# A change to a kernel

A Trainium2 kernel in raw Bass. Each change is traced through the code before it is run; then its result is given, and at the end why.

## The inputs

From the reference program:

~~~python
D_MODEL = 1024
BATCH = 1
SEQ = 256
DEPTH = 1
DEC_BATCH = 8
DEC_SEQ = 8
PAST_LEN = 2048
PAGE_SIZE = 128
N_META = 16
D_MIX = D_MODEL
C_A = D_MIX // 2
HEAD_A = 64
H_A = C_A // HEAD_A
C_B = D_MIX - C_A
CONV_W = 31
D_DECAY_LORA = 64
D_AAA_LORA = 64
D_GATE_LORA = 128
SHIFT_COLS = 3 * C_A + D_DECAY_LORA + D_AAA_LORA + D_GATE_LORA
IN_COLS = SHIFT_COLS + 2 * C_B
N_EXPERTS = 32
TOP_K = 4
D_FF = D_MODEL
SWIGLU_LIMIT = 7.0
SWIGLU_ALPHA = 1.702
MOE_BLOCK = 128
RMS_EPS = 1e-5
LN_EPS = 1e-5
GN_EPS = 64e-5
kernel_name = "rwkv7_conformer_conv_moe_hybrid_step"
~~~

The reference program's inputs, by name, type and shape:

~~~text
x_prompt: float32 [1, 256, 1024]
x_sample: float32 [8, 8, 1024]
state_wkv: float32 [1, 8, 8, 64, 64]
state_shift: float32 [1, 8, 1792]
state_conv: float32 [1, 8, 30, 512]
meta_tokens: float32 [16, 1024]
norm_mix: float32 [1, 1024]
w_in: float32 [1, 1024, 2816]
tshift_mu: float32 [1, 1792]
decay_w0: float32 [1, 512]
decay_w2: float32 [1, 64, 512]
iclr_a0: float32 [1, 512]
iclr_a2: float32 [1, 64, 512]
gate_g2: float32 [1, 128, 512]
k_k: float32 [1, 512]
k_a: float32 [1, 512]
r_k: float32 [1, 8, 64]
lnx_w: float32 [1, 512]
lnx_b: float32 [1, 512]
glu_b: float32 [1, 1024]
dw_weight: float32 [1, 31, 512]
dw_bias: float32 [1, 512]
conv_ln_w: float32 [1, 512]
conv_ln_b: float32 [1, 512]
w_out: float32 [1, 1024, 1024]
norm_ffn: float32 [1, 1024]
w_router: float32 [1, 1024, 32]
b_router: float32 [1, 32]
w_gate: float32 [1, 32, 1024, 1024]
b_gate: float32 [1, 32, 1024]
w_up: float32 [1, 32, 1024, 1024]
b_up: float32 [1, 32, 1024]
w_down: float32 [1, 32, 1024, 1024]
b_down: float32 [1, 32, 1024]
norm_final: float32 [1024]
~~~

## The kernel

This version passes the check below. Parts that the changes do not touch are left out, as marked.

~~~python
from contextlib import ExitStack
import concourse.bass as bass
from concourse import mybir
ALU = mybir.AluOpType
ACT = mybir.ActivationFunctionType
AX = mybir.AxisListType
F32 = mybir.dt.float32
BF16 = mybir.dt.bfloat16
I32 = mybir.dt.int32
U32 = mybir.dt.uint32
P = 128
DM = 1024
KC = DM // P
META, SEQ = 16, 256
NPR = META + SEQ
NSEQ, SL = 8, 8
NSA = NSEQ * SL
NT = NPR + NSA
TILES = [(0, 128), (128, 128), (256, NT - 256)]
CA, CB = 512, 512
NH, HD = 8, 64
NPAIR = NH // 2
# ... lines 23 to 36 left out
C = 64
# ... lines 38 to 42 left out
CHUNKS = [0, 64, 128, 192, 256, NPR]
LEVELS = [6, 6, 6, 6, 4, 3]
EXTP = HIST + NPR
EXTS = HIST + SL
def build(nc, a):
    ctx = ExitStack()
    with ctx:
# ... lines 50 to 62 left out
        arena = ctx.enter_context(nc.sbuf_tensor("arena", [P, arena_words], F32))
        cursor = [0]
        def shaped(v, *shape):
            if len(shape) == 2:
                return v.rearrange("p (a b) -> p a b", b=shape[1])
            if len(shape) == 3:
                return v.rearrange("p (a b c) -> p a b c", b=shape[1], c=shape[2])
            return v
        def take(*shape, dt=F32):
            n = 1
            for d in shape:
                n *= d
            words = (n + 1) // 2 if dt == BF16 else n
            v = arena[:, cursor[0]:cursor[0] + words]
            cursor[0] += words
            assert cursor[0] <= arena_words, (cursor[0], arena_words)
            if dt != F32:
                v = v.bitcast(dt)
            return shaped(v, *shape)
        def b3(ap, n):
            return ap.unsqueeze(2).broadcast_to([ap.shape[0], ap.shape[1], n])
        def b2(ap, n):
            return ap.unsqueeze(1).broadcast_to([ap.shape[0], n, ap.shape[1]])
        ident = take(P)
        ones = take(P)
# ... lines 88 to 94 stand in the diff
        rowf = take(1)
        tribf = take(P, dt=BF16)
        onesbf = take(P, dt=BF16)
        vecA = take(80)
        vecW = take(CW * 4)
        vecS = take(NSEQ * NBA)
# ... lines 101 to 110 left out
        Zc = take(NPAIR, HD)
        ZBD = take(NPAIR, P)
        mixer_start = cursor[0]
        rT, kT, vT, ldT, kkT, bT, gT, bonT, yT, zT = [take(4, NT) for _ in range(10)]
        zsBD = take(NSEQ * NPAIR, P)
# ... lines 116 to 125 left out
        def load_unit(sp, t):
            if t >= RING:
                sp.wait_ge(unit_used, t - RING + 1)
            if t < UNITS_IN:
                n = IN_ORDER[t]
                src = a["w_in"][0].rearrange("(c p) n -> p c n", p=P)[:, :, n * 256:(n + 1) * 256]
                sp.dma_start(slot(t, 256), src).then_inc(unit_landed[t % RING], 16)
            else:
                u = OUT_ORDER[t - UNITS_IN]
                src = a["w_out"][0].rearrange("(c p) n -> p c n", p=P)[:, 2 * u:2 * u + 2, :]
                sp.dma_start(slot(t, DM), src).then_inc(unit_landed[t % RING], 16)
        def wait_unit(eng, t):
            eng.wait_ge(unit_landed[t % RING], 16 * (t // RING + 1))
        def diag(ap, i):
            return ap[64 * i:64 * i + 64, :, 64 * i:64 * i + 64]
        def half(ap, i):
            return ap[64 * i:64 * i + 64]
        def chain(eng, s):
            n = [0]
            def link(ins):
                n[0] += 1
                ins.then_inc(s, 1)
                eng.wait_ge(s, n[0])
# ... lines 149 to 166 left out
        icol, irow, ixor, itmp, rowm = [yi[:, P * i:P * i + P].bitcast(I32) for i in range(5)]
# ... lines 168 to 236 left out
        with nc.Block() as block:
            @block.sync
            def _(sp):
# ... lines 240 to 302 left out
            def _(act):
# ... lines 304 to 335 left out
                for n, cb in enumerate(order):
                    wait_proj(act, n)
                    src = bank[:, n % 4, 0:NT]
# ... lines 339 to 386 left out
                nc.scalar.copy(csT[0:NSA, :], bank[0:NSA, 2, :]).then_inc(cout_copied, 1)
                for g in range(8):
                    act.wait_ge(s0_turned, g + 1)
                    src = shaped(bank[0:64, g % 2, :], 4, P)
                    for i in range(2):
                        nc.scalar.copy(zsBD[64 * i:64 * i + 64, 4 * g:4 * g + 4, 64 * i:64 * i + 64],
                                       src[:, :, 64 * i:64 * i + 64]).then_inc(s0_read, 1)
            @block.tensor
            def _(pe):
# ... lines 396 to 399 left out
                nc.tensor.transpose(bank[:, 7, 2 * P:2 * P + NSEQ * NBA], vrow[0:NSEQ * NBA, 2, :],
                                    ident[0:NSEQ * NBA, 0:NSEQ * NBA]).then_inc(rows_turned, 1)
# ... lines 402 to 449 left out
                nc.tensor.transpose(bank[0:NBA * (1 + NSEQ), 0, 0:P], lastc[:, :], ident).then_inc(last_turned, 1)
# ... lines 451 to 470 left out
            @block.vector
            def _(dve):
                link = chain(dve, dve_step)
                V = nc.vector
                dve.wait_ge(iota_done, 2)
# ... lines 476 to 482 stand in the diff
                V.tensor_copy(rowf, irow[:, 0:1])
                V.tensor_copy(slot_iota, icol[:, 0:C])
                V.tensor_copy(exp_iota, icol[:, 0:NE])
                link(V.tensor_scalar(rowm, irow, 63, None, ALU.bitwise_and))
                link(V.tensor_scalar(itmp, ixor, 63, None, ALU.bitwise_and))
                for l in range(7):
# ... lines 489 to 497 stand in the diff
                V.tensor_tensor(strict[:, 1, :], strict[:, 0, :], geq[:, 3, :], ALU.mult)
                V.tensor_tensor(incl[:, 1, :], incl[:, 0, :], geq[:, 3, :], ALU.mult)
                link(V.tensor_scalar(itmp, rowm, 3, None, ALU.logical_shift_right))
                link(V.tensor_tensor(seqrow, itmp[:, 0:NSEQ], icol[:, 0:NSEQ], ALU.is_equal))
                dve.wait_ge(x_in, 16 * 5)
# ... lines 503 to 545 left out
                for i, cb in enumerate(a_order):
                    b = i % 2
                    dst = [rT, kT, vT][cb // 4][:, cb % 4, :] if cb < 12 else lor_in[:, cb - 12, :]
# ... lines 549 to 559 left out
                for j in range(4):
                    last = V.tensor_scalar(kkT[:, j, :], kT[:, j, :], vecA[:, V_KK + j:V_KK + j + 1], None, ALU.mult)
# ... lines 562 to 570 left out
                for j in range(4):
                    last = V.tensor_scalar(tmpA[:, j, :], bT[:, j, :], vecA[:, V_KA + j:V_KA + j + 1],
# ... lines 573 to 576 left out
                for j in range(4):
                    last = V.scalar_tensor_tensor(tmpA[:, j, :], rT[:, j, :], vecA[:, V_RK + j:V_RK + j + 1],
                                                  kT[:, j, :], ALU.mult, ALU.mult)
                last.then_inc(rk_ready, 1)
                for j in range(4):
                    dve.wait_ge(rk_sum, j + 1)
                    V.tensor_tensor(bonT[:, j, :], bank[:, 4 + j, 0:NT], vT[:, j, :], ALU.mult)
        next_stage()
        cursor[0] = mixer_end
        bufs = []
# ... lines 587 to 596 stand in the diff
            b["BtBD"] = take(NPAIR, P)
# ... lines 598 to 615 stand in the diff
        Ux = shaped(flat[:, 2048:4096], NPAIR, 512)
        zso = shaped(flat[:, 4096:6144], NPAIR, 512)
        szb = bufs[1]["BtBD"]
# ... lines 619 to 638 stand in the diff
                return bank[:, 4 * q + i, :]
            with nc.Block() as block:
                @block.gpsimd
                def _(pool):
# ... lines 643 to 649 stand in the diff
                        pool.wait_ge(S["zeroed"], 1)
                    for q, c in enumerate(pair):
                        b, ts = bufs[q], CHUNKS[c]
                        for i in range(2):
                            last = T.tensor_copy(diag(b["VBD"], i), half(vT, i)[:, :, ts:ts + C])
                        last.then_inc(S["vbd_ready"], 1)
                    for q, c in enumerate(pair):
                        b, ts = bufs[q], CHUNKS[c]
                        pool.wait_ge(S["eml_ready"], c + 1)
                        for i in range(2):
                            last = T.tensor_tensor(diag(b["BtBD"], i), half(bT, i)[:, :, ts:ts + C],
                                                   half(b["emL"], i), ALU.mult)
                        last.then_inc(S["btbd_ready"], 1)
                        pool.wait_ge(S["q_ready"], c + 1)
                        for i in range(2):
                            last = T.tensor_copy(diag(b["KqBD"], i), half(b["KqR"][:, :, 0, :], i))
                        last.then_inc(S["kqbd_ready"], 1)
                    for q, c in enumerate(pair):
                        b = bufs[q]
                        pool.wait_ge(S["vtok_ready"], c + 1)
# ... lines 670 to 695 stand in the diff
                    for q, c in enumerate(pair):
                        b = bufs[q]
                        act.wait_ge(S["ld_turned"], c + 1)
                        A.copy(b["LDtok"].rearrange("p j c -> p (j c)")[0:C, :], bk(q, 0)[0:C, :])\
                            .then_inc(S["ldtok_ready"], 1)
                        act.wait_ge(S["cum_done"], c + 1)
                        A.copy(b["Lc"], shaped(bk(q, 1)[:, 0:NPAIR * C], NPAIR, C)).then_inc(S["lc_ready"], 1)
                        act.wait_ge(S["lc_ready"], c + 1)
                        A.activation(b["emL"], b["Lc"], ACT.Exp, scale=-1.0).then_inc(S["eml_ready"], 1)
                        A.activation(b["eL"], b["Lc"], ACT.Exp).then_inc(S["el_ready"], 1)
                        act.wait_ge(S["lx_ready"], c + 1)
                        A.activation(b["eLx"], b["Lx"], ACT.Exp).then_inc(S["elx_ready"], 1)
                    for q, c in enumerate(pair):
                        b = bufs[q]
                        act.wait_ge(S["v_turned"], c + 1)
                        A.copy(b["Vtok"].rearrange("p j c -> p (j c)"), bk(q, 0)).then_inc(S["vtok_ready"], 1)
                        act.wait_ge(S["k_turned"], c + 1)
# ... lines 713 to 737 stand in the diff
                        if c == 5:
                            act.wait_ge(S["sz_done"], 1)
                            A.copy(szb.rearrange("p j c -> p (j c)"), bk(q, 3)).then_inc(S["sz_read"], 1)
                            act.wait_ge(S["szt_turned"], 1)
                            src = shaped(bk(q, 0)[0:C, :], NPAIR, P)
                            for i in range(2):
# ... lines 744 to 756 stand in the diff
                    M = nc.tensor
                    for q, c in enumerate(pair):
                        b, ts = bufs[q], CHUNKS[c]
                        for j in range(NPAIR):
                            mm = M.transpose(bk(q, 0)[0:C, j * P:j * P + P], ldT[:, j, ts:ts + C], ident)
                        mm.then_inc(S["ld_turned"], 1)
                    for q, c in enumerate(pair):
# ... lines 764 to 768 left out
                        mm.then_inc(S["cum_done"], 1)
# ... lines 770 to 773 left out
                    for q, c in enumerate(pair):
# ... lines 775 to 779 left out
                        pe.wait_ge(S["btbd_ready"], c + 1)
# ... lines 781 to 783 left out
                    for q, c in enumerate(pair):
# ... lines 785 to 787 left out
                        for j in range(NPAIR):
                            mm = M.matmul(bk(q, 1)[:, j * P:j * P + P], b["KtBD"][:, j, :],
                                          b["KqR"][:, j, :, :], start=True, stop=True)
                        mm.then_inc(S["sk_done"], 1)
                        pe.wait_ge(S["ktok_ready"], c + 1)
                        for j in range(NPAIR):
                            mm = M.matmul(bk(q, 2)[:, j * P:j * P + P], b["BtBD"][:, j, :],
                                          b["KqR"][:, j, :, :], start=True, stop=True)
# ... lines 796 to 912 stand in the diff
                    dve.wait_ge(S["zeroed"], 1)
                    for q, c in enumerate(pair):
                        b, ts = bufs[q], CHUNKS[c]
                        dve.wait_ge(S["lc_ready"], c + 1)
                        V.tensor_tensor(b["Lx"], b["Lc"], ldT[:, :, ts:ts + C], ALU.subtract)\
                            .then_inc(S["lx_ready"], 1)
                        dve.wait_ge(S["eml_ready"], c + 1)
                        for i in range(2):
                            last = V.tensor_tensor(diag(b["KtBD"], i), half(kT, i)[:, :, ts:ts + C],
                                                   half(b["emL"], i), ALU.mult)
                        last.then_inc(S["ktbd_ready"], 1)
                        dve.wait_ge(S["elx_ready"], c + 1)
                        V.tensor_tensor(b["KqR"][:, :, 0, :], kkT[:, :, ts:ts + C], b["eLx"], ALU.mult)\
                            .then_inc(S["q_ready"], 1)
                        V.tensor_tensor(b["KqR"][:, :, 1, :], rT[:, :, ts:ts + C], b["eL"], ALU.mult)\
# ... lines 928 to 930 left out
                        V.tensor_scalar(b["Btok"].rearrange("p j c -> p (j c)"), bk(q, 3), own, None, ALU.mult)\
                            .then_inc(S["btok_ready"], 1)
                    for q, c in enumerate(pair):
                        b, w = bufs[q], int(c == 5)
                        dve.wait_ge(S["sk_done"], c + 1)
                        dve.wait_ge(S["v_turned"], c + 1)
                        src = shaped(bk(q, 1), NPAIR, P)
                        for i in range(2):
                            V.tensor_tensor(diag(b["AkT"], i), half(src[:, :, 0:C], i),
                                            b2(half(strict[:, w, :], i), NPAIR), ALU.mult)
# ... lines 941 to 965 stand in the diff
                        if c < 5:
                            V.tensor_copy(b["Wc"], shaped(bk(q, 0)[:, 0:NPAIR * C], NPAIR, C))\
                                .then_inc(S["wc_ready"], 1)
                            dve.wait_ge(S["z_done"], c + 1)
# ... lines 970 to 980 stand in the diff
                                            ALU.add).then_inc(S["wc_ready"], 1)
                            dve.wait_ge(S["un_ready"], 6)
                            for j in range(NPAIR):
                                V.tensor_tensor(shaped(Ux[:, j, :], NSEQ, HD), b2(b["Un"][:, j, :], NSEQ),
                                                b3(seqrow, HD), ALU.mult).then_inc(S["ux_ready"], 1)
                            dve.wait_ge(S["y_done"], 6)
                            V.tensor_tensor(yT[:, :, NPR:NT], shaped(bk(q, 1)[:, 0:NPAIR * C], NPAIR, C),
                                            szb[:, :, C:P], ALU.add).then_inc(S["sy_read"], 1)
                            zs = zsBD.rearrange("p (s j) v -> p s j v", j=NPAIR)
                            for j, bi in enumerate((0, 3, 2, 1)):
                                dve.wait_ge(S["zs_done"], j + 1)
                                zn = shaped(zso[:, j, :], NSEQ, HD)
                                for i in range(2):
                                    last = V.tensor_tensor(
                                        half(zn, i), half(shaped(bk(q, bi), NSEQ, HD), i),
                                        zs[64 * i:64 * i + 64, :, j, 64 * i:64 * i + 64], ALU.add)
                                last.then_inc(S["state_sum"], 1)
                                dve.wait_ge(S["state_sum"], 6 + j)
                                V.tensor_tensor(zn, zn, b3(b["eL"][:, j, SL - 1:C:SL], HD), ALU.mult)\
                                    .then_inc(S["zso_ready"], 1)
# ... lines 1001 to 1077 left out
        def load_expert_unit(sp, it, n, experts):
            w, h, u = UNITS[n]
            src = (down_src if w == "w_down" else gate_src)(a[w], experts[h], u)
# ... lines 1081 to 1091 left out
        with nc.Block() as block:
            @block.sync
            def _(sp):
# ... lines 1095 to 1133 left out
            def _(pool):
# ... lines 1135 to 1493 left out
                    V.tensor_scalar(t1, bank[:, 0, :], LIMIT, None, ALU.min).then_inc(F["t1_ready"], 1)
# ... lines 1495 to 1565 left out
~~~

## The check

Each version is built for the chip and then run in the instruction-level simulator with its race detector on. The run must end, and the outputs must be finite and agree with the reference within bounds. A version can fail by a data race, a semaphore race, a deadlock, NaN or inf, wrong values, a read of memory that it has not written, or a refusal by the build. The simulator fills memory that was never written with NaN and refuses most reads of bytes that still belong to an earlier tile.

## Change 1, to the kernel above

~~~diff
--- before.py
+++ after.py
@@ -88,7 +88,7 @@
         headones = take(P)
         strict = take(2, C)
         incl = take(2, C)
-        level0 = take(P)
+        identc = take(C)
         level = take(6, C)
         seqrow = take(NSEQ)
         row16 = take(2)
@@ -476,7 +476,6 @@
                 link(V.tensor_tensor(ixor, icol, irow, ALU.bitwise_xor))
                 V.tensor_scalar(ident, ixor, 0.0, None, ALU.is_equal)
                 V.tensor_scalar(headones, ixor, 64.0, None, ALU.is_lt)
-                V.tensor_scalar(level0, ixor, 1.0, None, ALU.is_equal)
                 link(V.memset(ones, 1.0))
                 V.memset(onesbf, 1.0).then_inc(consts_done, 1)
                 V.tensor_tensor(tribf, irow, icol, ALU.is_lt)
@@ -489,9 +488,11 @@
                     last = V.tensor_scalar(geq[:, l, :], itmp[:, 0:C], float(2 ** l), None, ALU.is_ge)
                 V.tensor_tensor(strict[:, 0, :], rowm[:, 0:C], icol[:, 0:C], ALU.is_lt)
                 V.tensor_tensor(incl[:, 0, :], rowm[:, 0:C], icol[:, 0:C], ALU.is_le)
+                V.tensor_tensor(identc, rowm[:, 0:C], icol[:, 0:C], ALU.is_equal)
                 V.tensor_scalar(row16[:, 0:1], rowm[:, 0:1], 16.0, None, ALU.is_lt)
                 link(V.memset(row16[:, 1:2], 1.0))
                 link(V.tensor_tensor(level[:, :, :], geq[:, 0:6, :], geq[:, 1:7, :], ALU.subtract))
+                link(V.tensor_tensor(level[:, :, :], level[:, :, :], b2(strict[:, 0, :], 6), ALU.mult))
                 link(V.tensor_scalar(itmp, irow, NE - 1, None, ALU.bitwise_and))
                 V.tensor_tensor(expert_row, itmp[:, 0:NE], icol[:, 0:NE], ALU.is_equal)
                 link(V.tensor_scalar(geq[:, 3, :], geq[:, 3, :], -1.0, 1.0, ALU.mult, ALU.add))
@@ -587,10 +588,10 @@
         for q in range(2):
             b = {}
             b["X"] = take(NPAIR, P)
-            b["T"] = take(NPAIR, C)
-            b["Yc"] = take(NPAIR, C)
+            b["A"] = take(NPAIR, C)
+            b["n"] = [take(NPAIR, C) for _ in range(2)]
             b["tmp"] = take(NPAIR, C)
-            b["Wc"] = take(NPAIR, C)
+            b["nraw"] = take(NPAIR, C)
             b["eL"] = take(NPAIR, C)
             b["KqR"] = take(NPAIR, 2, C)
             b["KtBD"] = take(NPAIR, P)
@@ -598,18 +599,18 @@
             b["KqBD"] = take(NPAIR, P)
             b["AkT"] = take(NPAIR, P)
             b["M1T"] = take(NPAIR, C)
-            b["AbT"] = take(NPAIR, P)
             b["M2T"] = take(NPAIR, C)
             b["Ktok"] = take(NPAIR, P)
             b["Btok"] = take(NPAIR, P)
             b["Vtok"] = take(NPAIR, P)
             b["Vc"] = take(NPAIR, C)
             b["Un"] = take(NPAIR, C)
-            b["LDtok"] = b["X"]
-            b["Lc"], b["Lx"] = b["T"], b["Yc"]
-            b["emL"], b["eLx"] = b["tmp"], b["Wc"]
+            b["LDtok"] = b["Btok"]
+            b["Lc"], b["Lx"] = b["A"], b["n"][1]
+            b["emL"], b["eLx"], b["Wc"] = b["tmp"], b["n"][0], b["n"][0]
             b["VBD"] = b["AkT"]
-            b["UnBD"] = b["KtBD"]
+            b["AT"] = b["UnBD"] = b["KtBD"]
+            b["E"] = b["BtBD"]
             bufs.append(b)
         flat = arena[:, mixer_start:mixer_start + 6 * 4 * NT]
         Vx = shaped(flat[:, 0:2048], NPAIR, 512)
@@ -619,20 +620,24 @@
         names = ["zeroed", "ld_turned", "ldtok_ready", "cum_done", "lc_ready", "lx_ready", "el_ready", "eml_ready",
                  "elx_ready", "ktbd_ready", "btbd_ready", "vbd_ready", "q_ready", "kqr_ready", "kqbd_ready",
                  "k_turned", "b_turned", "v_turned", "ktok_ready", "btok_ready", "vtok_ready", "vc_ready",
-                 "sk_done", "sb_done", "sk_read", "sb_read", "x1_ready", "x1_turned", "t1_ready",
-                 "nt_done", "yc_ready", "tnt_done", "t_ready", "t_turned", "x_ready",
-                 "w_done", "wc_ready", "u_done", "un_ready", "unbd_ready", "z_done", "z_ready", "zbd_ready",
+                 "sk_done", "sb_done", "sk_read", "sb_read", "n0_ready", "n0_turned", "nraw_ready", "a0_ready",
+                 "at0_ready", "nl_ready", "an_done", "e_ready", "atn_done", "at_ready", "an2_done", "a_ready",
+                 "x_ready",
+                 "w_done", "wc_ready", "u_done", "un_ready", "unbd_ready", "z_done", "z_ready", "zbd_used",
+                 "zbd_ready",
                  "y_done", "y_read", "sz_done", "sz_read", "szt_turned", "szt_ready",
-                 "vx_ready", "ux_ready", "zs_done", "zso_ready", "scan_step", "pick_ready", "state_sum", "sy_read"]
+                 "vx_ready", "ux_ready", "zs_done", "zso_ready", "state_sum", "sy_read"]
         S = {n: lsem("scan_" + n) for n in names}
         groups = [(0, 1), (2, 3), (4, 5)]
         plan = {g: [(l, q) for l in range(1, 6) for q in range(2) if l < LEVELS[groups[g][q]]] for g in range(3)}
-        number, final, n = {}, {}, 0
+        number, inner, whole = {}, {}, {}
         for g in range(3):
             for l, q in plan[g]:
-                number[(g, l, q)] = n
-                n += 1
-                final[groups[g][q]] = n
+                number[(g, l, q)] = len(number)
+                if l < LEVELS[groups[g][q]] - 1:
+                    inner[(g, l, q)] = len(inner)
+                else:
+                    whole[groups[g][q]] = len(whole) + 1
         def scan_block(g):
             pair = groups[g]
             def bk(q, i):
@@ -643,7 +648,7 @@
                     T = nc.gpsimd
                     if g == 0:
                         for q in range(2):
-                            for nm in ("KtBD", "BtBD", "KqBD", "AkT", "AbT"):
+                            for nm in ("X", "KtBD", "BtBD", "KqBD", "AkT"):
                                 T.memset(bufs[q][nm][:, :, :], 0.0)
                         T.memset(Zc[:, :, :], 0.0)
                         T.memset(ZBD[:, :, :], 0.0).then_inc(S["zeroed"], 1)
@@ -670,26 +675,20 @@
                         for i in range(2):
                             last = T.tensor_copy(half(b["Vc"], i), diag(b["Vtok"], i))
                         last.then_inc(S["vc_ready"], 1)
-                    for q, c in enumerate(pair):
-                        b = bufs[q]
-                        if c == 5:
-                            pool.wait_ge(S["vc_ready"], 6)
-                            pool.wait_ge(S["kqbd_ready"], 6)
-                            pool.wait_ge(S["zbd_ready"], 5)
-                            for j in range(NPAIR):
-                                T.tensor_tensor(shaped(Vx[:, j, :], NSEQ, HD), b2(b["Vc"][:, j, :], NSEQ),
-                                                b3(seqrow, HD), ALU.mult).then_inc(S["vx_ready"], 1)
-                            pool.wait_ge(S["vx_ready"], NPAIR)
-                        pool.wait_ge(S["un_ready"], c + 1)
-                        for i in range(2):
-                            last = T.tensor_copy(diag(b["UnBD"], i), half(b["Un"], i))
-                        last.then_inc(S["unbd_ready"], 1)
-                        if c < 5:
-                            pool.wait_ge(S["z_ready"], c + 1)
-                            pool.wait_ge(S["y_done"], c + 1)
-                            for i in range(2):
-                                last = T.tensor_copy(diag(ZBD, i), half(Zc, i))
-                            last.then_inc(S["zbd_ready"], 1)
+                    for l, q in plan[g]:
+                        b, m = bufs[q], number[(g, l, q)]
+                        if l == 1:
+                            pool.wait_ge(S["nraw_ready"], pair[q] + 1)
+                            pool.wait_ge(S["vc_ready"], pair[1] + 1)
+                        if l >= 3:
+                            pool.wait_ge(S["an_done"], number[(g, l - 2, q)] + 1)
+                        T.tensor_tensor(b["n"][l % 2], b["nraw"], b2(level[:, l, :], NPAIR), ALU.mult)\
+                            .then_inc(S["nl_ready"], 1)
+                    if pair[1] == 5:
+                        b = bufs[1]
+                        for j in range(NPAIR):
+                            T.tensor_tensor(shaped(Vx[:, j, :], NSEQ, HD), b2(b["Vc"][:, j, :], NSEQ),
+                                            b3(seqrow, HD), ALU.mult).then_inc(S["vx_ready"], 1)
                 @block.scalar
                 def _(act):
                     A = nc.scalar
@@ -713,25 +712,20 @@
                         own = row16[:, 0:1] if c == 4 else row16[:, 1:2]
                         A.activation(b["Ktok"].rearrange("p j c -> p (j c)"), bk(q, 2), ACT.Identity, scale=own)\
                             .then_inc(S["ktok_ready"], 1)
-                    for q, c in enumerate(pair):
-                        b = bufs[q]
-                        act.wait_ge(S["x1_turned"], c + 1)
-                        src = shaped(bk(q, 3), NPAIR, P)
-                        for i in range(2):
-                            last = A.copy(half(b["T"], i), diag(src, i))
-                        last.then_inc(S["t1_ready"], 1)
-                    for l in range(1, 6):
-                        qs = [q for q in range(2) if l < LEVELS[pair[q]]]
-                        for q in qs:
-                            b, m = bufs[q], number[(g, l, q)]
-                            act.wait_ge(S["nt_done"], m + 1)
-                            A.copy(b["Yc"], shaped(bk(q, 0)[:, 0:NPAIR * C], NPAIR, C)).then_inc(S["yc_ready"], 1)
-                        for q in qs:
-                            b, m = bufs[q], number[(g, l, q)]
-                            act.wait_ge(S["t_turned"], m + 1)
+                    for l, q in plan[g]:
+                        b, m = bufs[q], number[(g, l, q)]
+                        if (g, l, q) in inner:
+                            act.wait_ge(S["atn_done"], inner[(g, l, q)] + 1)
                             src = shaped(bk(q, 2)[0:C, :], NPAIR, P)
                             for i in range(2):
-                                last = A.copy(diag(b["X"], i), src[:, :, 64 * i:64 * i + 64])
+                                last = A.copy(diag(b["AT"], i), src[:, :, 64 * i:64 * i + 64])
+                            last.then_inc(S["at_ready"], 1)
+                            act.wait_ge(S["an2_done"], m + 1)
+                            A.copy(b["A"], shaped(bk(q, 1)[:, 0:NPAIR * C], NPAIR, C)).then_inc(S["a_ready"], 1)
+                        else:
+                            act.wait_ge(S["an2_done"], m + 1)
+                            for i in range(2):
+                                last = A.copy(diag(b["X"], i), half(shaped(bk(q, 1)[:, 0:NPAIR * C], NPAIR, C), i))
                             last.then_inc(S["x_ready"], 1)
                     for q, c in enumerate(pair):
                         b, ts = bufs[q], CHUNKS[c]
@@ -744,13 +738,17 @@
                                 last = A.copy(half(b["tmp"], i), src[:, :, 64 * i:64 * i + 64])
                             last.then_inc(S["szt_ready"], 1)
                         act.wait_ge(S["u_done"], c + 1)
-                        A.activation(b["Un"], shaped(bk(q, 2 if c == 5 else 1)[:, 0:NPAIR * C], NPAIR, C),
-                                     ACT.Identity, scale=-1.0).then_inc(S["un_ready"], 1)
-                        if c < 5:
-                            n_own = min(C, NPR - ts)
-                            act.wait_ge(S["y_done"], c + 1)
-                            A.copy(yT[:, :, ts:ts + n_own],
-                                   shaped(bk(q, 3)[:, 0:NPAIR * C], NPAIR, C)[:, :, 0:n_own])\
+                        u = shaped(bk(q, 2 if c == 5 else 1)[:, 0:NPAIR * C], NPAIR, C)
+                        A.activation(b["Un"], u, ACT.Identity, scale=-1.0).then_inc(S["un_ready"], 1)
+                        for i in range(2):
+                            last = A.activation(diag(b["UnBD"], i), half(u, i), ACT.Identity, scale=-1.0)
+                        last.then_inc(S["unbd_ready"], 1)
+                        done = ([(q - 1, c - 1)] if q == 1 and c - 1 < 5 else []) + ([(q, c)] if q == 1 and c < 5 else [])
+                        for yq, yc in done:
+                            n_own = min(C, NPR - CHUNKS[yc])
+                            act.wait_ge(S["y_done"], yc + 1)
+                            A.copy(yT[:, :, CHUNKS[yc]:CHUNKS[yc] + n_own],
+                                   shaped(bk(yq, 3)[:, 0:NPAIR * C], NPAIR, C)[:, :, 0:n_own])\
                                 .then_inc(S["y_read"], 1)
                 @block.tensor
                 def _(pe):
@@ -796,117 +794,134 @@
                         mm.then_inc(S["sb_done"], 1)
                     for q, c in enumerate(pair):
                         b = bufs[q]
-                        pe.wait_ge(S["x1_ready"], c + 1)
+                        pe.wait_ge(S["n0_ready"], c + 1)
                         pe.wait_ge(S["btok_ready"], c + 1)
                         for j in range(NPAIR):
-                            mm = M.transpose(bk(q, 3)[:, j * P:j * P + P], b["X"][:, j, :], ident)
-                        mm.then_inc(S["x1_turned"], 1)
+                            mm = M.transpose(bk(q, 3)[0:C, j * P:j * P + P], b["tmp"][:, j, :], ident)
+                        mm.then_inc(S["n0_turned"], 1)
                     for l in range(1, 6):
                         qs = [q for q in range(2) if l < LEVELS[pair[q]]]
                         for q in qs:
                             b, m = bufs[q], number[(g, l, q)]
+                            pe.wait_ge(S["nl_ready"], m + 1)
                             if l == 1:
-                                pe.wait_ge(S["t1_ready"], pair[q] + 1)
+                                pe.wait_ge(S["at0_ready"], pair[q] + 1)
                                 pe.wait_ge(S["vtok_ready"], pair[q] + 1)
+                            else:
+                                pe.wait_ge(S["at_ready"], inner[(g, l - 1, q)] + 1)
+                            for j in range(NPAIR):
+                                mm = M.matmul(bk(q, 0)[0:C, j * P:j * P + P], b["n"][l % 2][:, j, :],
+                                              b["AT"][:, j, :], start=True, stop=True)
+                            mm.then_inc(S["an_done"], 1)
+                        for q in qs:
+                            b, m = bufs[q], number[(g, l, q)]
+                            pe.wait_ge(S["e_ready"], m + 1)
+                            if l == 1:
+                                pe.wait_ge(S["a0_ready"], pair[q] + 1)
                                 pe.wait_ge(S["sb_read"], pair[q] + 1)
                                 pe.wait_ge(S["sk_read"], pair[q] + 1)
+                            else:
+                                pe.wait_ge(S["a_ready"], inner[(g, l - 1, q)] + 1)
+                            if (g, l, q) in inner:
+                                for j in range(NPAIR):
+                                    mm = M.matmul(bk(q, 2)[0:C, j * P:j * P + P], b["A"][:, j, :],
+                                                  b["E"][:, j, :], start=True, stop=True)
+                                mm.then_inc(S["atn_done"], 1)
                             for j in range(NPAIR):
-                                mm = M.matmul(bk(q, 0)[:, j * C:j * C + C], b["AbT"][:, j, :], b["T"][:, j, :],
+                                mm = M.matmul(bk(q, 1)[:, j * C:j * C + C], b["E"][:, j, :], b["A"][:, j, :],
                                               start=True, stop=True)
-                            mm.then_inc(S["nt_done"], 1)
-                        for q in qs:
-                            b, m = bufs[q], number[(g, l, q)]
-                            pe.wait_ge(S["yc_ready"], m + 1)
-                            if l > 1:
-                                pe.wait_ge(S["x_ready"], number[(g, l - 1, q)] + 1)
-                            for j in range(NPAIR):
-                                mm = M.matmul(bk(q, 1)[:, j * C:j * C + C], b["X"][:, j, :], b["Yc"][:, j, :],
-                                              start=True, stop=True)
-                            mm.then_inc(S["tnt_done"], 1)
-                        for q in qs:
-                            b, m = bufs[q], number[(g, l, q)]
-                            pe.wait_ge(S["t_ready"], m + 1)
-                            for j in range(NPAIR):
-                                mm = M.transpose(bk(q, 2)[0:C, j * P:j * P + P], b["T"][:, j, :], ident)
-                            mm.then_inc(S["t_turned"], 1)
-                    for q, c in enumerate(pair):
+                            mm.then_inc(S["an2_done"], 1)
+                    def y_part(q, lhs, rhs, start, stop):
+                        for j in range(NPAIR):
+                            mm = M.matmul(bk(q, 3)[:, j * C:j * C + C], lhs[:, j, :], rhs[:, j, :],
+                                          start=(start and j == 0), stop=(stop and j == NPAIR - 1))
+                        return mm
+                    def finish_y(q, c):
+                        pe.wait_ge(S["unbd_ready"], c + 1)
+                        y_part(q, bufs[q]["UnBD"], bufs[q]["M2T"], start=False, stop=True).then_inc(S["y_done"], 1)
+                    prompt = [(q, c) for q, c in enumerate(pair) if c < 5]
+                    for q, c in prompt:
+                        b = bufs[q]
+                        pe.wait_ge(S["vc_ready"], c + 1)
+                        if (g, LEVELS[c] - 2, q) in inner:
+                            pe.wait_ge(S["at_ready"], inner[(g, LEVELS[c] - 2, q)] + 1)
+                        for j in range(NPAIR):
+                            M.matmul(bk(q, 0)[:, j * C:j * C + C], b["AkT"][:, j, :], b["Vc"][:, j, :],
+                                     start=(j == 0), stop=False)
+                        for j in range(NPAIR):
+                            M.matmul(bk(q, 2)[:, j * C:j * C + C], b["Ktok"][:, j, :], b["Vc"][:, j, :],
+                                     start=(j == 0), stop=False)
+                    for q, c in prompt:
                         b = bufs[q]
                         pe.wait_ge(S["kqbd_ready"], c + 1)
-                        pe.wait_ge(S["vc_ready"], c + 1)
-                        pe.wait_ge(S["sk_read"], c + 1)
-                        if c < 5:
-                            if c == 0:
-                                pe.wait_ge(S["zeroed"], 1)
-                            else:
-                                pe.wait_ge(S["z_ready"], c)
-                            for j in range(NPAIR):
-                                M.matmul(bk(q, 0)[:, j * C:j * C + C], b["KqBD"][:, j, :], Zc[:, j, :],
-                                         start=True, stop=False)
-                                mm = M.matmul(bk(q, 0)[:, j * C:j * C + C], b["AkT"][:, j, :], b["Vc"][:, j, :],
-                                              start=False, stop=True)
-                            mm.then_inc(S["w_done"], 1)
-                            pe.wait_ge(S["x_ready"], final[c])
-                            pe.wait_ge(S["wc_ready"], c + 1)
-                            for j in range(NPAIR):
-                                mm = M.matmul(bk(q, 1)[:, j * C:j * C + C], b["X"][:, j, :], b["Wc"][:, j, :],
-                                              start=True, stop=True)
-                            mm.then_inc(S["u_done"], 1)
-                            pe.wait_ge(S["btok_ready"], c + 1)
-                            pe.wait_ge(S["un_ready"], c + 1)
-                            for j in range(NPAIR):
-                                M.matmul(bk(q, 2)[:, j * C:j * C + C], b["Ktok"][:, j, :], b["Vc"][:, j, :],
-                                         start=True, stop=False)
-                                mm = M.matmul(bk(q, 2)[:, j * C:j * C + C], b["Btok"][:, j, :], b["Un"][:, j, :],
-                                              start=False, stop=True)
-                            mm.then_inc(S["z_done"], 1)
-                            pe.wait_ge(S["unbd_ready"], c + 1)
-                            if c > 0:
-                                pe.wait_ge(S["zbd_ready"], c)
-                            for j in range(NPAIR):
-                                o = bk(q, 3)[:, j * C:j * C + C]
-                                M.matmul(o, ZBD[:, j, :], b["KqR"][:, j, 1, :], start=True, stop=False)
-                                M.matmul(o, b["Vtok"][:, j, :], b["M1T"][:, j, :], start=False, stop=False)
-                                mm = M.matmul(o, b["UnBD"][:, j, :], b["M2T"][:, j, :], start=False, stop=True)
-                            mm.then_inc(S["y_done"], 1)
+                        if c == 0:
+                            pe.wait_ge(S["zeroed"], 1)
                         else:
-                            o = shaped(bk(q, 3), NPAIR * 2, C)
-                            for j in range(NPAIR):
-                                for s in range(NSEQ):
-                                    mm = M.matmul(o[:, 2 * j:2 * j + 2, SL * s:SL * s + SL],
-                                                  zsBD[:, NPAIR * s + j, :],
-                                                  b["KqR"][:, j, :, SL * s:SL * s + SL], start=True, stop=True)
-                            mm.then_inc(S["sz_done"], 1)
-                            pe.wait_ge(S["x_ready"], final[c])
-                            for j in range(NPAIR):
-                                mm = M.matmul(bk(q, 1)[:, j * C:j * C + C], b["AkT"][:, j, :], b["Vc"][:, j, :],
-                                              start=True, stop=True)
-                            mm.then_inc(S["w_done"], 1)
-                            pe.wait_ge(S["sz_read"], 1)
-                            for j in range(NPAIR):
-                                mm = M.transpose(bk(q, 0)[0:C, j * P:j * P + P], szb[:, j, 0:C], ident)
-                            mm.then_inc(S["szt_turned"], 1)
-                            pe.wait_ge(S["wc_ready"], c + 1)
-                            for j in range(NPAIR):
-                                mm = M.matmul(bk(q, 2)[:, j * C:j * C + C], b["X"][:, j, :], b["Wc"][:, j, :],
-                                              start=True, stop=True)
-                            mm.then_inc(S["u_done"], 1)
-                            pe.wait_ge(S["unbd_ready"], c + 1)
-                            for j in range(NPAIR):
-                                o = bk(q, 1)[:, j * C:j * C + C]
-                                M.matmul(o, b["Vtok"][:, j, :], b["M1T"][:, j, :], start=True, stop=False)
-                                mm = M.matmul(o, b["UnBD"][:, j, :], b["M2T"][:, j, :], start=False, stop=True)
-                            mm.then_inc(S["y_done"], 1)
-                            pe.wait_ge(S["btok_ready"], c + 1)
-                            for j, i in enumerate((0, 3, 2, 1)):
-                                pe.wait_ge(S["vx_ready"], j + 1)
-                                pe.wait_ge(S["ux_ready"], j + 1)
-                                if i == 0:
-                                    pe.wait_ge(S["szt_ready"], 1)
-                                if i == 1:
-                                    pe.wait_ge(S["sy_read"], 1)
-                                M.matmul(bk(q, i), b["Ktok"][:, j, :], Vx[:, j, :], start=True, stop=False)
-                                M.matmul(bk(q, i), b["Btok"][:, j, :], Ux[:, j, :], start=False, stop=True)\
-                                    .then_inc(S["zs_done"], 1)
+                            pe.wait_ge(S["z_ready"], c)
+                        for j in range(NPAIR):
+                            mm = M.matmul(bk(q, 0)[:, j * C:j * C + C], b["KqBD"][:, j, :], Zc[:, j, :],
+                                          start=False, stop=(j == NPAIR - 1))
+                        mm.then_inc(S["w_done"], 1)
+                        if q == 1:
+                            finish_y(0, c - 1)
+                        y_part(q, b["Vtok"], b["M1T"], start=True, stop=False)
+                        pe.wait_ge(S["x_ready"], whole[c])
+                        pe.wait_ge(S["wc_ready"], c + 1)
+                        for j in range(NPAIR):
+                            mm = M.matmul(bk(q, 1)[:, j * C:j * C + C], b["X"][:, j, :], b["Wc"][:, j, :],
+                                          start=True, stop=True)
+                        mm.then_inc(S["u_done"], 1)
+                        if c > 0:
+                            pe.wait_ge(S["zbd_ready"], c)
+                        y_part(q, ZBD, b["KqR"][:, :, 1, :], start=False, stop=False).then_inc(S["zbd_used"], 1)
+                        pe.wait_ge(S["un_ready"], c + 1)
+                        for j in range(NPAIR):
+                            mm = M.matmul(bk(q, 2)[:, j * C:j * C + C], b["Btok"][:, j, :], b["Un"][:, j, :],
+                                          start=False, stop=(j == NPAIR - 1))
+                        mm.then_inc(S["z_done"], 1)
+                    finish_y(*prompt[-1])
+                    if pair[1] == 5:
+                        q, c, b = 1, 5, bufs[1]
+                        pe.wait_ge(S["kqbd_ready"], 6)
+                        pe.wait_ge(S["vc_ready"], 6)
+                        o = shaped(bk(q, 3), NPAIR * 2, C)
+                        for j in range(NPAIR):
+                            for s in range(NSEQ):
+                                mm = M.matmul(o[:, 2 * j:2 * j + 2, SL * s:SL * s + SL],
+                                              zsBD[:, NPAIR * s + j, :],
+                                              b["KqR"][:, j, :, SL * s:SL * s + SL], start=True, stop=True)
+                        mm.then_inc(S["sz_done"], 1)
+                        pe.wait_ge(S["x_ready"], whole[c])
+                        for j in range(NPAIR):
+                            mm = M.matmul(bk(q, 1)[:, j * C:j * C + C], b["AkT"][:, j, :], b["Vc"][:, j, :],
+                                          start=True, stop=True)
+                        mm.then_inc(S["w_done"], 1)
+                        pe.wait_ge(S["sz_read"], 1)
+                        for j in range(NPAIR):
+                            mm = M.transpose(bk(q, 0)[0:C, j * P:j * P + P], szb[:, j, 0:C], ident)
+                        mm.then_inc(S["szt_turned"], 1)
+                        pe.wait_ge(S["wc_ready"], c + 1)
+                        for j in range(NPAIR):
+                            mm = M.matmul(bk(q, 2)[:, j * C:j * C + C], b["X"][:, j, :], b["Wc"][:, j, :],
+                                          start=True, stop=True)
+                        mm.then_inc(S["u_done"], 1)
+                        pe.wait_ge(S["unbd_ready"], c + 1)
+                        for j in range(NPAIR):
+                            o = bk(q, 1)[:, j * C:j * C + C]
+                            M.matmul(o, b["Vtok"][:, j, :], b["M1T"][:, j, :], start=True, stop=False)
+                            mm = M.matmul(o, b["UnBD"][:, j, :], b["M2T"][:, j, :], start=False, stop=True)
+                        mm.then_inc(S["y_done"], 1)
+                        pe.wait_ge(S["btok_ready"], c + 1)
+                        for j, i in enumerate((0, 3, 2, 1)):
+                            pe.wait_ge(S["vx_ready"], j + 1)
+                            pe.wait_ge(S["ux_ready"], j + 1)
+                            if i == 0:
+                                pe.wait_ge(S["szt_ready"], 1)
+                            if i == 1:
+                                pe.wait_ge(S["sy_read"], 1)
+                            M.matmul(bk(q, i), b["Ktok"][:, j, :], Vx[:, j, :], start=True, stop=False)
+                            M.matmul(bk(q, i), b["Btok"][:, j, :], Ux[:, j, :], start=False, stop=True)\
+                                .then_inc(S["zs_done"], 1)
                 @block.vector
                 def _(dve):
                     V = nc.vector
@@ -941,25 +956,29 @@
                         V.tensor_tensor(b["M1T"], src[:, :, C:P], b2(incl[:, w, :], NPAIR), ALU.mult)\
                             .then_inc(S["sk_read"], 1)
                         dve.wait_ge(S["sb_done"], c + 1)
+                        dve.wait_ge(S["btbd_ready"], c + 1)
                         src = shaped(bk(q, 2), NPAIR, P)
-                        for i in range(2):
-                            V.tensor_tensor(diag(b["AbT"], i), half(src[:, :, 0:C], i),
-                                            b2(half(strict[:, w, :], i), NPAIR), ALU.mult)
+                        V.tensor_tensor(b["tmp"], src[:, :, 0:C], b2(level[:, 0, :], NPAIR), ALU.mult)\
+                            .then_inc(S["n0_ready"], 1)
+                        V.tensor_copy(b["nraw"], src[:, :, 0:C]).then_inc(S["nraw_ready"], 1)
                         V.tensor_tensor(b["M2T"], src[:, :, C:P], b2(incl[:, w, :], NPAIR), ALU.mult)\
                             .then_inc(S["sb_read"], 1)
-                        dve.wait_ge(S["sb_read"], c + 1)
-                        dve.wait_ge(S["cum_done"], c + 1)
-                        V.tensor_tensor(b["X"], b["AbT"], b2(level0, NPAIR), ALU.mult).then_inc(S["pick_ready"], 1)
-                        dve.wait_ge(S["pick_ready"], c + 1)
-                        V.tensor_tensor(b["X"], b2(ident, NPAIR), b["X"], ALU.subtract)\
-                            .then_inc(S["x1_ready"], 1)
+                        dve.wait_ge(S["n0_ready"], c + 1)
+                        V.tensor_tensor(b["A"], b2(identc, NPAIR), b["tmp"], ALU.subtract)\
+                            .then_inc(S["a0_ready"], 1)
+                    def identity_minus(dst, src):
+                        src = shaped(src[0:C, :], NPAIR, P)
+                        for i in range(2):
+                            last = V.tensor_tensor(diag(dst, i), b2(ident[0:C, 0:C], NPAIR),
+                                                   src[:, :, 64 * i:64 * i + 64], ALU.subtract)
+                        return last
+                    for q, c in enumerate(pair):
+                        dve.wait_ge(S["n0_turned"], c + 1)
+                        identity_minus(bufs[q]["AT"], bk(q, 3)).then_inc(S["at0_ready"], 1)
                     for l, q in plan[g]:
-                        b, m = bufs[q], number[(g, l, q)]
-                        dve.wait_ge(S["tnt_done"], m + 1)
-                        V.tensor_tensor(b["tmp"], shaped(bk(q, 1)[:, 0:NPAIR * C], NPAIR, C),
-                                        b2(level[:, l, :], NPAIR), ALU.mult).then_inc(S["scan_step"], 1)
-                        dve.wait_ge(S["scan_step"], m + 1)
-                        V.tensor_tensor(b["T"], b["T"], b["tmp"], ALU.subtract).then_inc(S["t_ready"], 1)
+                        m = number[(g, l, q)]
+                        dve.wait_ge(S["an_done"], m + 1)
+                        identity_minus(bufs[q]["E"], bk(q, 0)).then_inc(S["e_ready"], 1)
                     for q, c in enumerate(pair):
                         b, ts = bufs[q], CHUNKS[c]
                         dve.wait_ge(S["w_done"], c + 1)
@@ -970,11 +989,13 @@
                             V.tensor_tensor(b["tmp"], Zc, shaped(bk(q, 2)[:, 0:NPAIR * C], NPAIR, C), ALU.add)\
                                 .then_inc(S["state_sum"], 1)
                             end = min(C, NPR - ts) - 1
+                            g_end = b["eL"][:, :, end:end + 1].broadcast_to([P, NPAIR, C])
                             dve.wait_ge(S["state_sum"], c + 1)
-                            if c > 0:
-                                dve.wait_ge(S["zbd_ready"], c)
-                            V.tensor_tensor(Zc, b["tmp"], b["eL"][:, :, end:end + 1].broadcast_to([P, NPAIR, C]),
-                                            ALU.mult).then_inc(S["z_ready"], 1)
+                            V.tensor_tensor(Zc, b["tmp"], g_end, ALU.mult).then_inc(S["z_ready"], 1)
+                            dve.wait_ge(S["zbd_used"], c + 1)
+                            for i in range(2):
+                                last = V.tensor_tensor(diag(ZBD, i), half(b["tmp"], i), half(g_end, i), ALU.mult)
+                            last.then_inc(S["zbd_ready"], 1)
                         else:
                             dve.wait_ge(S["szt_ready"], 1)
                             V.tensor_tensor(b["Wc"], shaped(bk(q, 1)[:, 0:NPAIR * C], NPAIR, C), b["tmp"],
~~~

### Trace

1. Diff hunks in order.
- Constants: `level0` (128 words) becomes `identc` (64). `level` is multiplied by `strict[:, 0, :]`.
- Buffers: `T`, `Yc`, `Wc`, `AbT` go. `A`, `n[0]`, `n[1]`, `nraw` come. The aliases LDtok=Btok, Lc=A, Lx=n[1], eLx=Wc=n[0], AT=UnBD=KtBD and E=BtBD are set.
- Semaphores: ten names go and thirteen come. `number`, `inner`, `whole` replace `final`.
- Pool: zeroes `X`, makes `n[l%2]`, and writes Vx after the levels.
- Scalar: AT/A/X copies from banks 2 and 1, UnBD directly, delayed yT copies.
- Tensor: new level loop, early W and Z halves, split y.
- Vector: n0, nraw, A, `identity_minus`, and ZBD itself.

2. Is the algebra right? Bank 2 holds b_s·kq_t, so n stores N transposed. `level[l]` is geq[l]-geq[l+1], xor in [2^l, 2^(l+1)), times row<column. At level 0, A = I-n0 = T^T. The transpose of `tmp` gives N0, so AT = I-N0 = T. `an` = n^T·AT = N_l·T, and E = I-N_l·T. Bank 2 gives A^T·E = T-T·N_l·T. Bank 1 gives E^T·A, which is its transpose. X then holds T^T and U = X^T·Wc = T·Wc. For c=5 only xor<8 is used, which lies inside one 8-token sequence, so the missing `strict[:, 1]` changes nothing. For c=4 xor<16 is kept, as before.

3. Constants: `identc` compares `rowm`, already linked, with `icol`. The multiply reads `level`, whose subtraction is linked, and `strict[:, 0]`, which precedes two linked Vector instructions on the FIFO. The later change to `geq[:, 3]` comes after the level subtraction was waited for.

4. Do the off-diagonal blocks hold zeros? X, KtBD, BtBD, KqBD and AkT are memset in group 0. LDtok no longer lies on X, and AT, E, UnBD and X are written only through `diag`. `szb` fills BtBD completely, but only for c=5, after E's last reader. Those blocks stay zero when they are used.

5. Counters, group 2: the plan is (1,0),(1,1),(2,0),(2,1),(3,0), m=16+4=20..24 after two groups of ten. Inner are (1,0),(1,1),(2,0). Whole are (2,1), giving whole[5]=5, and (3,0), giving whole[4]=6. Scalar increments `x_ready` in that order, and PE waits 6 for c=4 and then 5 for c=5. Group 0: `inner` 0..7, whole[0]=1, whole[1]=2. A level above 1 always finds `inner[(g,l-1,q)]`. PE, Vector and Pool walk the same l, q order. Each new semaphore has one incrementing engine; `unbd_ready` moves wholly to Scalar and `zbd_ready` wholly to Vector.

6. Aliases written early. `tmp` over emL: the readers are Vector's KtBD, closed by `dve.wait_ge(S["sk_done"], c + 1)` since PE waits `ktbd_ready` before that product, and Pool's BtBD, closed by `dve.wait_ge(S["btbd_ready"], c + 1)`. A over Lc: Scalar reads Lc for emL and eL before eLx, and Vector has waited `elx_ready`. n[1] over Lx and n[0] over eLx: Pool waits `nraw_ready`, which follows Vector's elx wait and its KqR product. AT over KtBD follows `n0_turned`, later on PE than the K transpose and bank 1 product. E over BtBD follows `an_done`. Btok over LDtok is written after b_turned, past the cumulative matmul. TensorE matmuls complete in program order, so these waits cover earlier reads.

7. Level loop buffers. Level 1: n[1] with AT into bank 0 after `vtok_ready`. Vector writes E and `e_ready`; banks 2 and 1 are written after `sb_read` and `sk_read`. Scalar updates AT after `atn_done` and A after `an2_done`, so both readers of A are over. Level 3: Pool rewrites n[1] only after `an_done` of level 1. Bank 0 is rewritten after `e_ready` of level 2, bank 2 after `at_ready`, bank 1 after `a_ready`. Last level 5: no atn, and X is written from bank 1. E cannot be overwritten before the previous an2, since Vector waits for the following `an_done`.

8. Operand legality: `identity_minus` takes SBUF `ident[0:C]` and one PSUM input, both at partition 0, and writes partitions 64-127 for i=1. That is one PSUM input, and not two SBUF inputs, so the Trainium skill's page on VectorE gives a held instruction rather than its hang case. Pool's level and Vx products touch only `nraw`, `level`, `n`, `Vc`, `seqrow`, `Vx`, all SBUF, with each core on its own partitions.

9. PSUM groups. The Trainium skill's PSUM page says `first_mm` clears the bits of the whole bank in the written quadrants. Bank 0: AkT·Vc starts only at j=0 over 128 partitions, j=1..3 find clear bits and overwrite, then KqBD·Zc adds. Nothing else starts in bank 0 between. Bank 2 does the same with Ktok then Btok. Bank 3: Vtok·M1T starts at j=0, ZBD adds, UnBD adds in `finish_y`. Between q=0's opening and its finish, only banks (0,1), (0,2), (1,0) are touched. Each per-j sum keeps its columns.

10. Does starting early collide with a reader? Bank 0's last reader is E, covered by `e_ready`. Bank 2's last reader is AT, covered by `at_ready` at LEVELS-2: inner 4 for c<4, inner 2 for c=4. Bank 3's reader was `at0_ready`. `btok_ready` and `ktok_ready` were waited earlier, and M1T and M2T at level 1.

11. Can the scan deadlock? Chunk 0: w_done, Wc, u_done, Un and UnBD, z_done, z_ready. Chunk 1: PE waits z_ready 1, then w_done, then `finish_y(0, 0)` on unbd_ready 1, which Scalar sends without waiting for y. Scalar copies y of chunks 0 and 1 only after UnBD of chunk 1. In group 2, Scalar at q=1 finishes c=5's UnBD and then waits y_done 5, already issued before the c=5 section. It closes.

12. State: Zc is overwritten after z_done, past its PE reader. ZBD waits `zbd_used` c+1, incremented before z_done on PE. PE waits `zbd_ready` c before the next use. `tmp` is waited for by `state_sum`, whose five increments leave the c=5 count at 6+j.

13. Vx covers words 0-2047 over rT and part of kT. The removed waits were kqbd and zbd. Pool has waited nraw_ready 6, after Vector's last rT and kT reads, and vc_ready 6 for its own Vc. Ux follows un_ready 6.

14. c=5: `sz` in bank 3 follows at0. AkT·Vc in bank 1 follows X's read by x_ready. szb over E follows sz_done, later than an2. `tmp` is rewritten by Scalar after szt_turned. y in bank 1 follows wc_ready, and bank 2 is reused after `unbd_ready`.

15. Space falls: +256-512 words per buffer, -64 for the constant. Semaphores grow by three, and the total cannot be formed from the printed lines.

16. Weighing: no fault remains. The riskiest new access is the reuse of KtBD and BtBD as AT and E, closed by PE order through `n0_turned` and `an_done`. The semaphore total and the left-out lines leave some doubt. The forecast is a pass.

Verdict before the run: it passes the check (chance of passing: 83 in 100).

### Result

The version passed the check.

## Why change 1 passed

A near version failed with a data race:

~~~text
RaceCondition: Single-core race (core 0)
READ(arena) without proper synchronization with prior op WRITE(arena) which is Activation instruction #246, but this READ is only synchronized with Activation instructions through #245.
Prior Instruction I-2598 : ACT TensorCopy wait:S[scan_an2_done]>=25 out=[dt.float32@arena_set+21885:[[36800, 64], [128, 4], [1, 64]]] in=[dt.float32@bank_set+512:[[4096, 64], [1, 256]]] 
[cut]
~~~

From that version to this one:

~~~diff
--- before.py
+++ after.py
@@ -631,5 +631,5 @@
         groups = [(0, 1), (2, 3), (4, 5)]
         plan = {g: [(l, q) for l in range(1, 6) for q in range(2) if l < LEVELS[groups[g][q]]] for g in range(3)}
-        number, inner = {}, {}
+        number, inner, whole = {}, {}, {}
         for g in range(3):
             for l, q in plan[g]:
@@ -637,4 +637,6 @@
                 if l < LEVELS[groups[g][q]] - 1:
                     inner[(g, l, q)] = len(inner)
+                else:
+                    whole[groups[g][q]] = len(whole) + 1
         def scan_block(g):
             pair = groups[g]
@@ -864,5 +866,5 @@
                             finish_y(0, c - 1)
                         y_part(q, b["Vtok"], b["M1T"], start=True, stop=False)
-                        pe.wait_ge(S["x_ready"], c + 1)
+                        pe.wait_ge(S["x_ready"], whole[c])
                         pe.wait_ge(S["wc_ready"], c + 1)
                         for j in range(NPAIR):
@@ -890,5 +892,5 @@
                                               b["KqR"][:, j, :, SL * s:SL * s + SL], start=True, stop=True)
                         mm.then_inc(S["sz_done"], 1)
-                        pe.wait_ge(S["x_ready"], c + 1)
+                        pe.wait_ge(S["x_ready"], whole[c])
                         for j in range(NPAIR):
                             mm = M.matmul(bk(q, 1)[:, j * C:j * C + C], b["AkT"][:, j, :], b["Vc"][:, j, :],
~~~

The easiest place to break is the wait for the finished inverse `X` in group 2. `LEVELS` ends in 4 and 3, so the plan there is (1,0), (1,1), (2,0), (2,1), (3,0) as (level, q), with numbers 20 to 24. The last level of chunk 5 comes before the last level of chunk 4. Scalar increments `x_ready` in that order: chunk 5 gives the fifth, chunk 4 the sixth. `whole[groups[g][q]] = len(whole) + 1` records this, so `pe.wait_ge(S["x_ready"], whole[c])` waits for 6 at c=4.

The near version waited for c+1 = 5 at c=4, a value that chunk 5's copy already meets. The message names the Scalar copy with `wait:S[scan_an2_done]>=25`, which is m+1 for number 24, level 3 of q=0. It reads `bank_set+512`, bank 1. The unordered reader is cut off; it is likely the chunk 4 matmul `b["X"][:, j, :]` with `b["Wc"]`. The deciding rule comes from the code: a count on a shared semaphore stands for the order of its increments, not for the chunk index. For chunks 0 to 3 both counts agree. A chip run was not run.

The trace in hindsight. The forecast was right. Step 5 decided it: numbers 20 to 24, `whole[5]=5`, `whole[4]=6`, and PE waiting for 6 at c=4 all recount correctly. Step 1's ten names out and thirteen in, and step 15's net of three more semaphores, also recount correctly. Step 6 rested on left-out lines for the `b_turned` wait before `Btok` is written. The pass settles, in the simulator, the doubts on the semaphore total and on the lines left out.

To carry over. When several chunks share one completion semaphore and run different numbers of levels, list the increments in issue order and compare each wait count with the position of its own chunk, above all in the group where the chunks finish out of index order.
